# A change to a kernel

A Trainium2 kernel in raw Bass. Each change is traced through the code before it is run; then its result is given, and at the end why.

## The inputs

From the reference program:

~~~python
D_MODEL = 1024
BATCH = 1
SEQ = 1024
DEPTH = 1
CHUNK = 64
RET_HEADS = 8
RET_DQK = 64
RET_DV = 128
SB_HEADS = 8
SB_DH = 64
SB_BLOCK = 128
D_FF = 4 * D_MODEL
ROPE_BASE = 10000.0
EPS = 1e-6
RET_QK = RET_HEADS * RET_DQK
RET_V = RET_HEADS * RET_DV
SB_W = SB_HEADS * SB_DH
IN_SPLITS = (RET_QK, RET_QK, RET_V, RET_V, SB_W, SB_W, SB_W, D_MODEL, D_MODEL)
D_IN = 2 * RET_QK + 2 * RET_V + 3 * SB_W + 2 * D_MODEL
kernel_name = "hybrid_retention_stickbreaking_block"
_drawn_inputs = setup_inputs
def setup_inputs(seed: int = 0) -> dict:
    key = jax.random.key(seed)
    ks = jax.random.split(key, 18)
    nrm = jax.random.normal
    f32 = jnp.float32
    x = nrm(ks[0], (BATCH, SEQ, D_MODEL), f32)
    c = nrm(ks[1], (BATCH, D_MODEL), f32)
    offset = jax.random.randint(ks[2], (BATCH, 1), 0, 256, dtype=jnp.int32) * CHUNK
    positions = (offset + jnp.arange(SEQ, dtype=jnp.int32)[None, :]).astype(jnp.int32)
    ada_w = nrm(ks[3], (DEPTH, D_MODEL, 6 * D_MODEL), f32) * D_MODEL ** -0.5
    ada_b = 0.01 * nrm(ks[4], (DEPTH, 6 * D_MODEL), f32)
    pre_mix_g = 1.0 + 0.02 * nrm(ks[5], (DEPTH, D_MODEL), f32)
    post_mix_g = 1.0 + 0.02 * nrm(ks[6], (DEPTH, D_MODEL), f32)
    pre_ffn_g = 1.0 + 0.02 * nrm(ks[7], (DEPTH, D_MODEL), f32)
    post_ffn_g = 1.0 + 0.02 * nrm(ks[8], (DEPTH, D_MODEL), f32)
    w_in = nrm(ks[9], (DEPTH, D_MODEL, D_IN), f32) * D_MODEL ** -0.5
    ret_gn_g = 1.0 + 0.02 * nrm(ks[10], (DEPTH, RET_V), f32)
    w_ret_branch = nrm(ks[11], (DEPTH, RET_V, D_MODEL), f32) * RET_V ** -0.5
    w_sb_branch = nrm(ks[12], (DEPTH, SB_W, D_MODEL), f32) * SB_W ** -0.5
    w_out = nrm(ks[13], (DEPTH, D_MODEL, D_MODEL), f32) * D_MODEL ** -0.5
    w_ff1 = nrm(ks[14], (DEPTH, D_MODEL, D_FF), f32) * D_MODEL ** -0.5
    w_ff2 = nrm(ks[15], (DEPTH, D_FF, D_MODEL), f32) * D_FF ** -0.5
    return {"x": x, "c": c, "positions": positions, "ada_w": ada_w, "ada_b": ada_b,
            "pre_mix_g": pre_mix_g, "post_mix_g": post_mix_g, "pre_ffn_g": pre_ffn_g,
            "post_ffn_g": post_ffn_g, "w_in": w_in, "ret_gn_g": ret_gn_g,
            "w_ret_branch": w_ret_branch, "w_sb_branch": w_sb_branch, "w_out": w_out,
            "w_ff1": w_ff1, "w_ff2": w_ff2}
def setup_inputs(seed=0):
    import zlib
    import numpy as np
    out = dict(_drawn_inputs(seed))
    spreads = {}
    factors = {'ada_b': 3.199,
     'pre_mix_g': 3.441,
     'post_mix_g': 4.805,
     'pre_ffn_g': 53.121,
     'post_ffn_g': 81.11,
     'ret_gn_g': 60.729}
    for name, (base, spread) in spreads.items():
        noise = np.random.default_rng([zlib.crc32(name.encode()), seed]).standard_normal(out[name].shape)
        drawn = base * np.exp(spread * noise) if base else spread * noise
        out[name] = __import__('jax').numpy.asarray(drawn.astype(out[name].dtype))
    for name, factor in factors.items():
        out[name] = (out[name] * factor).astype(out[name].dtype)
    return out
~~~

## The kernel

This version passes the check below. Parts that the changes do not touch are left out, as marked.

~~~python
import math
from contextlib import ExitStack
import numpy as np
import concourse.bass as bass
from concourse import mybir
P = 128
D = 1024
S = 1024
T = S // P
KC = D // P
HALF = 512
CHUNK = 64
# ... lines 13 to 19 left out
GATE_G, GATE_TILES = 2, 16
RET_G, RET_TILES = 4, 18
# ... lines 22 to 27 left out
PC_MERGE = PC_GATE + 3 * GATE_G
# ... lines 29 to 31 left out
PIECES = PC_RET + 3 * RET_G
TL_STICK = 1
TL_GATE = TL_STICK + STICK_G * STICK_TILES
TL_RET = TL_GATE + GATE_G * GATE_TILES
TL_MERGE = TL_RET + RET_G * RET_TILES
# ... lines 37 to 40 left out
EA_RET = EA_GATE + 8 * GATE_G
EA_MERGE = EA_RET + 8 * RET_G
# ... lines 43 to 45 left out
EV_RET = EV_GATE + 8 * GATE_G
EV_MERGE = EV_RET + 12 * RET_G
# ... lines 48 to 51 left out
RAW_RET = RAW_GATE + 6 * GATE_G
# ... lines 53 to 116 left out
SUM_USE = (2, 0, 1, 3)
RING_X, RING_A, RING_B = range(3)
SUM_SLOTS = ((RING_X, RING_A, RING_B, RING_X), (RING_A, RING_B, RING_X, RING_A), (RING_B, RING_X, RING_A, RING_B), (RING_X, RING_A, RING_X, RING_A))
RING_AT = (((2, 6), (0, 4)), ((6, 6), (4, 4)), ((6, 6), (4, 4)), ((6, 6), None))
def sum_turn(g, j):
    return sum(row.count(SUM_SLOTS[g][j]) for row in SUM_SLOTS[:g]) + SUM_SLOTS[g][:j + 1].count(SUM_SLOTS[g][j])
# ... lines 123 to 139 left out
def build_block(nc, x, wstream, ada, ada_rows, smalls, pos, ident, maskd, dprime, adab, postg, out, m1_dram, mods, x2_dram, ops, aops):
# ... lines 141 to 144 left out
    with ctx:
# ... lines 146 to 212 left out
        with ExitStack() as c:
            sbt_lo = sb("sbt_lo", [P, 4, S], f32r, c)
            m1s = sb("m1s", [P, KC, S], f32, c)
            sbt_hi = sb("sbt_hi", [P, 4, S], f32r, c)
            sb("gate_gap", [P, 2, HALF], f32, c)
            acc = sb("acc", [P, 4, 2, HALF], f32, c)
# ... lines 219 to 224 left out
                vr = sb("vr", [P, T, 256], f32, c2)
# ... lines 226 to 257 left out
        def sum_ring(g, j, part):
            slot = SUM_SLOTS[g][j]
            if slot == RING_X:
                return extra[:, part, :, :].rearrange("p k n -> p (k n)")
            c = RING_AT[g][slot - 1][part]
            return (r_hi, r_lo)[part][:, c:c + 2, :].rearrange("p a n -> p (a n)")
# ... lines 264 to 277 left out
            return ps[:, (6, 7, 0, 1)[j], :]
        def branch_bank(j):
            return ps[:, (4, 5, 2, 3)[j], :]
        def ada_bank(v, hv):
            return px[0:1, (0, 2, 0, 0)[v] + hv, :]
        def tile_bank(n):
            return ps[:, n, :] if n < 2 else ps[:, 3, :] if n % 2 == 0 else ps[:, 7, :]
        def z_bank(x, w):
            return ps[:, x % 3, 0:w]
        smalls_in, masks_in, n1_recip, x_rows_in, c_ready = sem("smalls_in"), sem("masks_in"), sem("n1_recip"), [sem(f"x_rows_in{n}") for n in range(6)], sem("c_ready")
        raw_full = [sem("raw_full0"), sem("raw_full1")]
        zero_set = sem("zero_set")
        w_split, stick_whi, out_whi = sem("w_split"), sem("stick_whi"), sem("out_whi")
        gemm_done = sem("gemm_done")
        ev_act, ev_dve = sem("ev_act"), sem("ev_dve")
        ada_sum, n1_sc = sem("ada_sum"), sem("n1_sc")
        ada_acc, ada_row_in = sem("ada_acc"), [sem(f"ada_row_in{n}") for n in range(ADA_RING)]
        ada_mm, ada_ev, mods_out = sem("ada_mm"), sem("ada_ev"), sem("mods_out")
        act_own, dve_own = sem("act_own"), sem("dve_own")
        ang_ready, trig_done = sem("ang_ready"), sem("trig_done")
        n1_root, n1_x, n1_tr, n1_split = sem("n1_root"), sem("n1_x"), sem("n1_tr"), sem("n1_split")
        ada_in = [sem(f"ada_in{n}") for n in range(ADA_V + 1)]
        qk_low, ada_half = sem("qk_low"), sem("ada_half")
        z_done, sg_done, scan_done, a_done = sem("z_done"), sem("sg_done"), sem("scan_done"), sem("a_done")
        at_tr, at_ready, av_done = sem("at_tr"), sem("at_ready"), sem("av_done")
        sbt_ready, sbt_split, pad_set = sem("sbt_ready"), sem("sbt_split"), sem("pad_set")
        m1_out, m1_in, cols_in, cols_ready = sem("m1_out"), sem("m1_in"), sem("cols_in"), sem("cols_ready")
        dp_in, rot_done, qk_tr, qkT_ready = [sem("dp_in0"), sem("dp_in1")], sem("rot_done"), sem("qk_tr"), sem("qkT_ready")
        as_val, as_hi, as_out = sem("as_val"), sem("as_hi"), sem("as_out")
        ret_raw, rr_in = [sem("ret_raw0"), sem("ret_raw1")], [sem("rr_in_x"), sem("rr_in_a"), sem("rr_in_b")]
        ret_val, r_wsum, r_wph, r_whi, r_wlo, rot_part = sem("ret_val"), sem("r_wsum"), sem("r_wph"), sem("r_whi"), sem("r_wlo"), sem("rot_part")
        kdec_done, s_done, st_ready, kv_done = sem("kdec_done"), sem("s_done"), sem("st_ready"), sem("kv_done")
        state_done, o_done, o_copied = sem("state_done"), sem("o_done"), sem("o_copied")
        rvar_ready, rroot_done, rnorm_done = sem("rvar_ready"), sem("rroot_done"), sem("rnorm_done")
        sig_done, r_tr, r_gated, r_hi_done, r_lo_done = (
            sem("sig_done"), sem("r_tr"), sem("r_gated"), sem("r_hi_done"), sem("r_lo_done"))
        gl_mm, mix_hi, mix_lo = sem("gl_mm"), sem("mix_hi"), sem("mix_lo")
        rows_in, gtg_ready, x_in = sem("rows_in"), sem("gtg_ready"), [sem("x_in_lo"), sem("x_in_hi"), sem("x_in_last")]
        y_root, x2_root, x2_ready, x2_out, n2_x, n2_tr, n2_sc, n2_split = (
            sem("y_root"), sem("x2_root"), sem("x2_ready"), sem("x2_out"), sem("n2_x"), sem("n2_tr"), sem("n2_sc"), sem("n2_split"))
        ff_sq, ff_hi, ff_lo, ff_s = sem("ff_sq"), sem("ff_hi"), sem("ff_lo"), sem("ff_s")
        w2_in, ff_whi, ff_wlo, ff_t, ff_ev = [sem(f"w2_in{b}") for b in range(4)], sem("ff_whi"), sem("ff_wlo"), sem("ff_t"), sem("ff_ev")
        fin_root, fin_x2, fin_gain = sem("fin_root"), sem("fin_x2"), sem("fin_gain")
        fin_ready, out_done, rows2_in = sem("fin_ready"), sem("out_done"), sem("rows2_in")
        gtg2_ready = sem("gtg2_ready")
        t2_part, r_out, s_val, s_hi, s_out = sem("t2_part"), sem("r_out"), sem("s_val"), sem("s_hi"), [sem(f"s_out{n}") for n in range(3)]
        w1_in, w1_t, ring_in = [sem(f"w1_in{b}") for b in range(4)], sem("w1_t"), [sem(f"ring_in{n}") for n in range(3)]
        h_mm, h_copy, h_add, h_relu = sem("h_mm"), sem("h_copy"), sem("h_add"), sem("h_relu")
        block = ctx.enter_context(nc.Block())
        @block.sync
        def _(sp):
            def load(src, slot, after):
                if after is not None:
                    sp.wait_ge(*after)
                sp.dma_start(raw[:, slot, :], src).then_inc(raw_full[slot], 16)
            xv = x.rearrange("(t p) d -> p t d", p=P)
            def x_load(n, lo, hi):
                sp.dma_start(xs[:, (lo + 4) % T:(hi + 3) % T + 1, :], xv[:, lo:hi, :]).then_inc(x_rows_in[n], 16)
            def ada_load(n, lo, hi):
                sp.dma_start(ada_s[:, lo:hi, :], ada[lo:hi, :, :].rearrange("k p n -> p k n")).then_inc(ada_in[n], 16)
            sp.dma_start(sm[:, :], smalls[:, :]).then_inc(smalls_in, 16)
            sp.dma_start(pos_i[:, :], pos[:, :]).then_inc(smalls_in, 16)
            load(wstream[0, :, :], 0, None)
            load(wstream[1, :, :], 1, None)
            x_load(0, 0, 2)
            x_load(1, 2, 4)
            for n in range(ADA_V - 1):
                ada_load(n, 2 * n, 2 * n + 2)
            for n in range(ADA_V - 1, ADA_V + 1):
                ada_load(n, n + 7, n + 8)
            def piece_in(n):
                for h in range(2):
                    load(wstream[2 * n + h, :, :], h, (w_split, 4 * n + 2 * h - 2))
            def ada_rows_in(lo, hi):
                for m in range(lo, hi):
                    if m >= ADA_RING:
                        sp.wait_ge(ada_acc, m - ADA_RING + 1)
                    sp.dma_start(ada_r[:, m % ADA_RING, :], ada_rows[m, :, :]).then_inc(ada_row_in[m % ADA_RING], 16)
            piece_in(1)
            for n in range(2, 6):
# ... lines 358 to 383 stand in the diff
            ret_load(1, 0, B22, r_wlo, 1)
            ret_load(1, 0, B21, r_wsum, 2)
            b11_again(0)
            sums_load(0, 1, gemm_done, TL_RET)
            sums_load(0, 2, gemm_done, TL_RET)
            for g in range(RET_G):
                tl = TL_RET + RET_TILES * g
                if g:
                    ret_load(1, g, B22, r_wlo, 9 * g + 1)
                    ret_load(1, g, B21, r_wsum, 4 * g + 2)
                    b11_again(g)
# ... lines 395 to 409 stand in the diff
                    sums_load(g + 1, 2, gemm_done, tl + 14)
            sp.wait_ge(r_wlo, 9 * RET_G)
            with sp.Fori(PC_MERGE, PC_FF) as n:
                for slot in range(2):
                    load(wstream[ds(2 * n + slot, 1), :, :].rearrange("a p n -> (a p) n"), slot,
                         (w_split, 4 * n + 2 * slot - 2))
            def unit(g, j):
                return wstream[ds(2 * PC_FF + 8 * g + j, 1), :, :].rearrange("a p n -> (a p) n")
            def ff_second(g, b, after):
                sp.wait_ge(*after)
                sp.dma_start(w2[:, b, :], unit(g, 4 + b)).then_inc(w2_in[b], 16)
            for c in range(2):
                load(unit(0, c), c, (w_split, 4 * PC_FF - 2 + 2 * c))
            for c in range(2, 4):
                load(unit(0, c), c - 2, (ff_wlo, c - 1))
            sp.wait_ge(gemm_done, TL_FF)
            sp.dma_start(xb[:, 3, :], x.rearrange("(t p) d -> p t d", p=P)[:, 7, :]).then_inc(x_in[2], 16)
            for b in range(4):
                ff_second(0, b, (gemm_done, TL_FF))
            sp.wait_ge(n2_split, 32)
            for o, k, th in ((O_R11, 0, 0), (O_R12, 4, 0), (O_R22, 4, 1)):
                for part, a in enumerate((r_hi, r_lo)):
                    sp.dma_start(ops[o, :, part, :, :], a[:, k:k + 4, th * HALF:(th + 1) * HALF].bitcast(f32)).then_inc(r_out, 16)
            for c in range(2):
                load(unit(1, c), c, (ff_wlo, 2 + c + 1))
            for b, p in ((0, P5), (1, P7), (3, P3), (2, P2)):
                ff_second(1, b, (ff_wlo, 4 + p + 1))
            for c in range(2, 4):
                load(unit(1, c), c - 2, (ff_wlo, FF_UNITS + c - 1))
            def w1_load(g, b, *after):
                sp.wait_ge(*after)
                sp.dma_start(w1[b], unit(g, b)).then_inc(w1_in[b], 16)
            def ring_load(o, *after):
                sp.wait_ge(*after)
                sp.dma_start(ring[:, Q_RING[o], :, :, :].bitcast(f32), ops[o, :, :, :, :]).then_inc(ring_in[Q_RING[o]], 16)
            for b in range(2):
                w1_load(2, b, ff_wlo, FF_UNITS + 3 + b)
            for k in range(4):
                for pair, lo_done, to in ((0, 10, ops[O_S2:O_S3 + 1]), (1, 12, ops[O_S1:O_S4 + 1:2])):
                    slot = SUM_SLOT[2 * k + pair]
                    sp.wait_ge(s_val, 12 * k + lo_done)
                    for part, f in enumerate((f_hi, f_lo)):
                        sp.dma_start(to[:, :, part, k, :].rearrange("s p n -> p s n"), f[:, slot, :, :].bitcast(f32)).then_inc(s_out[slot], 16)
            sp.wait_ge(r_out, 16 * 6)
            for slot in range(3):
                sp.wait_ge(s_out[slot], 32 * SUM_SLOT.count(slot))
            for o in range(3):
                ring_load(o, gemm_done, TL_FF + FF_TILES + 8)
            for b in range(2, 4):
                w1_load(2, b, gemm_done, TL_FF + FF_TILES + 8)
            for b, p in ((0, P5), (1, P7), (3, P3), (2, P2)):
                ff_second(2, b, (ff_wlo, FF_UNITS + 4 + p + 1))
            def h_done(g, q):
                return h_mm, W_TILES * (g - FF_PLAIN) + 2 * q + 2
            with sp.Fori(FF_PLAIN, FF_G - 1) as g:
                wu = w_unit(g)
                sp.wait_ge(w1_t, 4 * (g - FF_PLAIN) + 1)
                w1_load(g + 1, 0, ff_wlo, wu + Q1 + 1)
                ring_load(3, *h_done(g, 0))
                ring_load(4, *h_done(g, 1))
                ring_load(5, *h_done(g, 2))
                w1_load(g + 1, 1, ff_wlo, wu + Q7 + 1)
                ring_load(6, *h_done(g, 3))
                ring_load(1, *h_done(g, 4))
                w1_load(g + 1, 2, ff_wlo, wu + Q4 + 1)
                ring_load(2, *h_done(g, 5))
                ring_load(0, *h_done(g, 6))
                w1_load(g + 1, 3, ff_wlo, wu + Q3 + 1)
                for b, p in ((0, P5), (1, P7), (3, P3), (2, P2)):
                    ff_second(g + 1, b, (ff_wlo, wu + 7 + p + 1))
            for o in range(3, 7):
                ring_load(o, *h_done(FF_G - 1, o - 3))
            sp.wait_ge(ff_wlo, w_unit(FF_G - 1) + Q3 + 1)
            sp.wait_ge(h_mm, h_done(FF_G - 1, Q4)[1])
            for th in range(2):
                sp.dma_start(rl_f[:, 4 * th:4 * th + 4, :], x2_dram[:, 4 * th:4 * th + 4, :]).then_inc(fin_x2, 16)
            ov = out.rearrange("(t p) d -> p t d", p=P)
            for n, t in enumerate(LAST_T[:-1]):
                sp.wait_ge(fin_ready, n + 1)
                sp.dma_start(ov[:, t, :], y[:, t, :]).then_inc(out_done, 16)
# ... lines 490 to 495 left out
        def _(pool):
# ... lines 497 to 527 left out
            for g in range(RET_G):
# ... lines 529 to 566 left out
            pool.wait_ge(rnorm_done, 16 * RET_G)
# ... lines 568 to 702 left out
        def _(pe):
# ... lines 704 to 712 left out
            def piece_T(n, slot, xh, xl, free, bank=lambda j: pg[:, j % 4, :], chunks=KC, cols=256, order=TT, after=None):
                pe.wait_ge(w_split, 4 * n + 4)
                for j, (m, th) in enumerate(order):
# ... lines 716 to 721 left out
                    if after:
                        after(j)
            def piece_N(n, slot, xh, xl, free, chunks=KC, cols=256, after=None, tiles=range(T), bank=lambda t: pg[:, t % 4, 0:256], ready=None):
                pe.wait_ge(w_split, 4 * n + 4)
                for t in tiles:
# ... lines 727 to 732 left out
                    if after:
                        after(t)
# ... lines 735 to 884 left out
            for g in range(GATE_G):
                ea, ev = EA_GATE + 8 * g, EV_GATE + 8 * g
                n = PC_GATE + 3 * g
                if g:
                    piece_T(n, g % 2, a_hi, a_lo, lambda j: (ev_dve, ev - 3 + j))
# ... lines 890 to 895 left out
                piece_T(n + 2, g % 2, sbt_hi, sbt_lo, lambda j: (ev_act, ea + j + 5) if j < 4 else (ev_dve, ev + j - 3),
                        chunks=4, cols=HALF, order=tuple((m, th) for m in range(4) for th in range(2)))
                ada_row(3 * g)
            def ret_group(g):
# ... lines 900 to 907 left out
                def bank_free(n, b):
                    return (None, (ev_dve, ev - 3 + b), (ev_dve, ev - 1 + b), (ev_act, ea + 1 + b), (ev_act, ea + 5 + b),
                            (ev_dve, ev + 1 + b), (ev_act, ea + 3 + b))[n]
                def ret_product(n):
# ... lines 912 to 914 left out
                    if o is not None:
                        j = SUM_USE.index(o)
                        sum_hi, sum_lo = (sum_ring(g, j, part_) for part_ in range(2))
                        pe.wait_ge(rr_in[SUM_SLOTS[g][j]], 32 * sum_turn(g, j))
# ... lines 919 to 958 left out
                for i in range(4):
                    qk_transposed(4 + i)
                    if i == 0:
                        pe.wait_ge(ev_dve, ev + 7)
                    g_steps(i, i + 1)
                pe.wait_ge(ev_dve, ev + 8)
# ... lines 965 to 999 left out
            for g in range(RET_G):
                ret_group(g)
            def last_r(j):
                for u in ((0, 1), (2,), (3,), ())[j]:
                    r_transposed(RET_G - 1, u)
            piece_T(PC_MERGE, 0, a_hi, a_lo, lambda j: None if j < 2 else (ev_dve, EV_MERGE - 5 + j), bank=gate_bank, after=last_r)
            pe.wait_ge(r_lo_done, 4 * RET_G)
            piece_T(PC_MERGE + 1, 1, r_hi, r_lo, lambda j: None if j < 2 else (ev_dve, EV_MERGE - 3 + j), bank=branch_bank)
            with pe.Fori(1, MERGE_G) as g:
                piece_T(PC_MERGE + 2 * g, 0, a_hi, a_lo, lambda j: (ev_act, EA_MERGE + 4 * g - 3 + j), bank=gate_bank)
                piece_T(PC_MERGE + 2 * g + 1, 1, r_hi, r_lo, lambda j: (ev_dve, EV_MERGE + 4 * g - 3 + j), bank=branch_bank)
# ... lines 1011 to 1019 left out
            for p in range(OUT_G):
                if p == 4:
                    pe.wait_ge(mix_lo, 10)
                def after(t):
# ... lines 1024 to 1027 left out
                piece_N(PC_OUT + p, p % 2, a_hi, a_lo,
                        lambda t: (ev_act, EA_OUT + 4 * p + t % 4 - 3) if p else (ev_act, EA_MERGE + 4 * MERGE_G - 1 + t) if t < 2
                        else (ev_dve, EV_MERGE + 4 * MERGE_G - 3 + t),
                        after=after, tiles=range(4 * (p // 4), 4 * (p // 4) + 4),
# ... lines 1032 to 1111 left out
            def ff_last(g):
                ev, tl = FF_EVS * g, w_tiles(g)
                hidden_products(g)
                for n in range(16):
# ... lines 1116 to 1119 left out
                    elif n < 8:
# ... lines 1121 to 1123 left out
                    for k in range(4):
# ... lines 1125 to 1131 left out
                        elif b == 0:
# ... lines 1133 to 1143 left out
        def _(act):
# ... lines 1145 to 1184 left out
            def high(n):
# ... lines 1186 to 1190 left out
                elif kind == "a":
                    m, th = TT[tok]
                    nc.scalar.activation(m1s[:, m, th * HALF:(th + 1) * HALF], bank, ACT.Sigmoid).then_inc(ev_act, 1)
# ... lines 1194 to 1196 left out
            def sums_high(k, pair):
                act.wait_ge(as_val, 12 * k + (5, 8)[pair])
                if 2 * k + pair:
                    act.wait_ge(as_out, 32 * (2 * k + pair))
                for n in range(2):
                    nc.scalar.activation(as_r[:, 4 + n, :], as_f[:, 2 * pair + n, :], ACT.Copy).then_inc(as_hi, 1)
            def sums_store(k, pair):
                parts = as_r[:, :, :].bitcast(f32).rearrange("p (a b) n -> p a b n", b=2)
                act.wait_ge(as_val, 12 * k + 10 + 2 * pair)
                for part, a in enumerate((pair, 2)):
                    act.dma_start(aops[2 * pair:2 * pair + 2, :, part, k, :].rearrange("o p n -> p o n"), parts[:, a, :, :]).then_inc(as_out, 16)
            late = None
            high(0)
            high(1)
            for u in CHUNKS_AFTER[1]:
                scale_x(u)
            for U in range(ALL_UNITS + 3):
                if U >= 3 and (U - 3) % N_UNITS in LAST_UNIT:
                    G, k = divmod(U - 3, N_UNITS)
                    i = UNITS[k][0]
                    act.wait_ge(av_done, T * G + i + 1)
                    nc.scalar.activation(sbt_f[:, G, i * P:(i + 1) * P], px[:, 2, 0:P], ACT.Copy).then_inc(sbt_ready, 1)
                if 2 <= U < ALL_UNITS + 2:
                    _, b0, b1, _ = UNITS[(U - 2) % N_UNITS]
                    w = (b1 - b0) * P
                    act.wait_ge(at_tr, 2 * (U - 1))
                    nc.scalar.activation(aT[:, :, 0:w], px[:, 0:2, 0:w], ACT.Copy).then_inc(at_ready, 1)
                if U < ALL_UNITS:
                    _, b0, b1, _ = UNITS[U % N_UNITS]
                    w = (b1 - b0) * P
                    for h in range(2):
                        z = z_bank(2 * U + h, w)
                        act.wait_ge(z_done, 2 * U + h + 1)
                        nc.scalar.activation(uu[:, U % 2, h, HALF - w:HALF], z, ACT.Sigmoid, scale=-1.0).then_inc(sg_done, 1)
                        nc.scalar.activation(sg[:, U % 2, h, 0:w], z, ACT.Sigmoid).then_inc(sg_done, 1)
                if late is not None:
                    piece_high(late, 1)
                    late = None
                for n, _, k1 in STICK_BESIDE.get(U, ()):
                    if k1 == KC:
                        high(n)
                        if n in SLOT_FREE:
                            piece_high(SLOT_FREE[n], 0)
                            if SLOT_FREE[n] == 2:
                                piece_high(2, 1)
                            else:
                                late = SLOT_FREE[n]
                    for u in CHUNKS_AFTER.get(n, ()):
                        scale_x(u)
                if U in SUM_HIGH:
                    sums_high(*SUM_HIGH[U])
                if U in SUM_STORE:
                    sums_store(*SUM_STORE[U])
            def row_out(v):
                act.wait_ge(ada_mm, 1 + v + 1)
                for hv in range(2):
                    nc.scalar.activation(acc[0:1, v, hv, :], ada_bank(v, hv), ACT.Copy).then_inc(ada_ev, 1)
                act.wait_ge(ada_ev, 2 + 2 * v + 2)
                act.dma_start(mods[v:v + 1, :], acc[0:1, v, :, :].rearrange("p a n -> p (a n)")).then_inc(mods_out, 16)
            for g in range(GATE_G):
                for j in range(8):
                    if g == 0 and j < 4:
                        continue
                    m, th = TT[j % 4]
                    act.wait_ge(gemm_done, TL_GATE + GATE_TILES * g + j + 1)
                    nc.scalar.activation(m1s[:, 4 * g + 2 * (j // 4) + m, th * HALF:(th + 1) * HALF],
                                         pg[:, j % 4, :], ACT.Sigmoid).then_inc(ev_act, 1)
                    if g and j == 1:
                        act.wait_ge(ev_dve, 8)
                        act.dma_start(m1_dram[:, 0:4, :], m1s[:, 0:4, :]).then_inc(m1_out, 16)
                    if g and j in (3, 7):
                        row_out(1 + j // 4)
                row_out(3 * g)
            def columns_in():
                with nc.allow_non_contiguous_dma(reason="two short vectors, one value per partition"):
                    act.dma_start(scale2[:, :], mods[1, :].rearrange("(c p) -> p c", p=P)).then_inc(cols_in, 16)
                    act.dma_start(shift2[:, :], mods[2, :].rearrange("(c p) -> p c", p=P)).then_inc(cols_in, 16)
            def ret_high(slot, src, *waits):
                for w in waits:
                    act.wait_ge(*w)
                nc.scalar.activation(w_hi4[:, slot, :], src, ACT.Copy).then_inc(r_whi, 1)
            def ret_copy(dst, bank, done):
                act.wait_ge(gemm_done, done)
                nc.scalar.activation(dst.rearrange("p t n -> p (t n)"), ps[:, bank, :], ACT.Copy).then_inc(ev_act, 1)
            def r_high(g, u):
                th, h = divmod(u, 2)
                act.wait_ge(r_gated, 4 * g + u + 1)
                nc.scalar.activation(r_hi[:, 2 * g + h, th * HALF:(th + 1) * HALF], wide[:, u % 2, :], ACT.Copy).then_inc(r_hi_done, 1)
            def ret_group(g):
                tl = TL_RET + RET_TILES * g
                act.dma_start(dp[:, g % 2, :, :], dprime[g, :, :, :]).then_inc(dp_in[g % 2], 16)
                s0, s1, s2, s3 = RET_SLOT[g]
# ... lines 1289 to 1296 stand in the diff
                    r_high(g - 1, 1)
                ret_high(s0, w_val[:, s3, :], (r_wsum, 4 * g + 3), (gemm_done, tl + 2))
                if g:
                    r_high(g - 1, 2)
                    r_high(g - 1, 3)
                for b in range(2):
                    ret_copy(qk[:, 2 * b:2 * b + 2, :], RX + b, tl + 1 + b)
                for b in range(2):
                    ret_copy(vr[:, 4 + 2 * b:6 + 2 * b, :], RY + b, tl + 3 + b)
                ret_high(s1, w_val[:, s1, :], (r_wsum, 4 * g + 4))
                ret_high(s2, raw[:, 1, :], (ret_raw[1], 16 * (5 * g + 4)), (gemm_done, tl + 6))
                for b in range(2):
                    ret_copy(vr[:, 2 * b:2 * b + 2, :], RX + b, tl + 7 + b)
                ret_high(s0, raw[:, 0, :], (ret_raw[0], 16 * (2 * g + 2)), (gemm_done, tl + 8))
# ... lines 1311 to 1316 stand in the diff
                    for h in range(2):
                        part = qk[:, i, P + 64 * h:P + 64 * h + 64]
                        last = nc.scalar.activation(part, part, ACT.Copy, scale=sm[:, C_KDEC + 2 * g + h:C_KDEC + 2 * g + h + 1])
                    last.then_inc(kdec_done, 1)
                for i in range(T):
                    act.wait_ge(o_done, 8 * g + i + 1)
                    nc.scalar.activation(qk[:, i, :].rearrange("p (h n) -> p h n", h=2),
                                         o_banks, ACT.Copy).then_inc(o_copied, 1)
                if g == 0:
                    columns_in()
                act.wait_ge(rvar_ready, 2 * g + 2)
                nc.scalar.activation(tiny[:, 48:64], tiny[:, 32:48], ACT.Sqrt).then_inc(rroot_done, 1)
                for j in range(4):
                    act.wait_ge(gemm_done, tl + 14 + j + 1)
                    if j >= 2:
                        act.wait_ge(ev_dve, EV_RET + 12 * g + 8 + j - 1)
                    nc.scalar.activation(wide[:, j % 2, :], pg[:, j % 4, :], ACT.Sigmoid).then_inc(sig_done, 1)
            for g in range(RET_G):
                ret_group(g)
            for u in range(4):
                r_high(RET_G - 1, u)
            act.wait_ge(r_lo_done, 4 * RET_G)
            act.dma_start(m1[:, :, :], m1_dram[:, :, :]).then_inc(m1_in, 16)
            with act.Fori(0, MERGE_G) as g:
                for j in range(4):
                    act.wait_ge(gemm_done, TL_MERGE + MERGE_TILES * g + j + 1)
                    act.wait_ge(gl_mm, 4 * g + j + 1)
                    nc.scalar.activation(gate[:, j % 2, :], gate_bank(j), ACT.Sigmoid).then_inc(ev_act, 1)
            act.wait_ge(gemm_done, TL_MERGE + MERGE_TILES * (MERGE_G - 1) + 4)
            for u, (c, cols) in enumerate(MIX):
                act.wait_ge(gl_mm, 2 + (12 if u < 6 else 14 if u < 8 else 16))
                nc.scalar.activation(a_hi[:, c, cols], m1[:, c, cols], ACT.Copy).then_inc(mix_hi, 1)
            act.wait_ge(gemm_done, TL_OUT)
            xv = x.rearrange("(t p) d -> p t d", p=P)
            act.dma_start(gtg1, halves(mods[0:1, :].broadcast_to([P, D]))).then_inc(rows_in, 16)
            act.dma_start(x_hi[:, 0:2, :], halves(adab[2:3, :].broadcast_to([P, D]))).then_inc(rows_in, 16)
            act.dma_start(x_hi[:, 2:4, :], halves(postg[0:1, :].broadcast_to([P, D]))).then_inc(rows_in, 16)
            for q in range(4):
                act.dma_start(x_lo[:, 2 * q:2 * q + 2, :], halves(xv[:, q, :])).then_inc(x_in[0], 16)
            scratch = gate[:, :, :].rearrange("p a n -> p (a n)")
            def root_mean_square(src, mean, root, sem, squares=scratch):
                own(nc.scalar.activation(squares, src, ACT.Square, scale=D ** -0.5, accum_out=mean))
                nc.scalar.activation(root, mean, ACT.Sqrt, bias=tiny[:, 91:92]).then_inc(sem, 1)
            def square_y(t):
                act.wait_ge(ev_act, EA_OUT + (16 if t < 4 else 29 + t - 4))
                root_mean_square(y[:, t, :], tiny[:, t:t + 1], tiny[:, 16 + t:17 + t], y_root)
            def square_x2(t):
                act.wait_ge(x2_ready, t + 1)
                act.dma_start(x2_dram[:, t, :], y[:, t, :]).then_inc(x2_out, 16)
                root_mean_square(y[:, t, :], tiny[:, 8 + t:9 + t], tiny[:, 24 + t:25 + t], x2_root)
            def scale_h2(u):
                c = u % KC
                act.wait_ge(n2_tr, u + 1)
                nc.scalar.activation(px[:, u % 4, :], px[:, u % 4, :], ACT.Identity, bias=shift2[:, c:c + 1],
                                     scale=scale2[:, c:c + 1]).then_inc(n2_sc, 1)
            def out_high(j, h):
                act.wait_ge(raw_full[h], 16 * (RAW_OUT // 2 + j + 1))
                act.wait_ge(gemm_done, TL_OUT + OUT_TILES * (j - 1))
                nc.scalar.activation(w_hi[:, j % 2, h * RAW:(h + 1) * RAW], raw[:, h, :], ACT.Copy).then_inc(out_whi, 1)
            def ff_high(c):
                act.wait_ge(raw_full[c % 2], 16 * (RAW_FF // 2 + c // 2 + 1))
                act.wait_ge(gemm_done, TL_FF - 4 if c < 2 else TL_FF)
                nc.scalar.activation(w_hi4[:, c, :], raw[:, c % 2, :], ACT.Copy).then_inc(ff_whi, 1)
            act.wait_ge(cols_ready, 1)
            for e in range(OUT_TILES * OUT_G):
                p, q = divmod(e % 16, 4)
                idx = e - 16
                act.wait_ge(gemm_done, TL_OUT + e + 1)
                if e % 16 == 0:
                    act.wait_ge(mix_lo, 6 if e == 0 else 10)
                nc.scalar.activation(y[:, 4 * (e // 16) + q, p * 256:(p + 1) * 256], pg[:, e % 4, 0:256], ACT.Copy).then_inc(ev_act, 1)
                if idx == -1:
                    act.wait_ge(gtg_ready, 1)
                    for t in range(4, 7):
                        act.dma_start(x_hi[:, 2 * t - 8:2 * t - 6, :], halves(xv[:, t, :])).then_inc(x_in[1], 16)
                if 0 <= idx < 4:
                    square_y(idx)
                if 2 <= idx < 6:
                    square_x2(idx - 2)
                if 15 <= e < 25 and e % 4 in (3, 0):
# ... lines 1397 to 1599 left out
        def _(dve):
# ... lines 1601 to 1672 left out
            def a_sums(k, start, end):
                def step(n, out_, in0, in1, op, after=0):
                    if after:
                        dve.wait_ge(as_val, 12 * k + after)
# ... lines 1677 to 1681 left out
                for n in range(start, end):
                    if n == 0:
                        if k:
                            dve.wait_ge(as_out, 64 * k)
                        step(1, x1, h11, l11, ALU.add)
                    elif n == 1:
                        step(2, x3, x1, h21, ALU.subtract, 1)
                    elif n == 2:
                        step(3, x3, x3, l21, ALU.subtract, 2)
                    elif n == 3:
                        step(4, x2_, h22, x3, ALU.subtract, 3)
                    elif n == 4:
                        step(5, x2_, x2_, l22, ALU.add, 4)
                    elif n == 5:
                        step(6, x1, x2_, x1, ALU.add, 5)
                    elif n == 6:
                        step(7, x4, h12, x2_, ALU.subtract)
                    elif n == 7:
# ... lines 1700 to 1744 left out
            def ada_step(m):
# ... lines 1746 to 1748 left out
                for e in range(2):
# ... lines 1750 to 1753 left out
                    elif n:
# ... lines 1755 to 1761 left out
            for g in range(GATE_G):
                for m in range(12, 28) if g else range(4):
                    ada_step(m)
                for j in range(8):
                    m, th = divmod(j, 2)
                    dst = m1s[:, 4 * g + m, th * HALF:(th + 1) * HALF]
                    dve.wait_ge(gemm_done, TL_GATE + GATE_TILES * g + 8 + j + 1)
                    dve.wait_ge(ev_act, EA_GATE + 8 * g + 8)
                    V.tensor_tensor(dst, pg[:, j % 4, :], dst, ALU.mult).then_inc(ev_dve, 1)
                    if j < 4 or not g:
                        ada_step((28 if g else 4) + j)
            dve.wait_ge(mods_out, 16 * 4)
            def ret_group(g, sub, it):
# ... lines 1775 to 1790 left out
                def add_bank(dst, bank, op, n, *after):
                    flat = dst.rearrange("p t n -> p (t n)")
                    for w in after:
                        dve.wait_ge(*w)
                    V.tensor_tensor(flat, flat, ps[:, bank, :], op).then_inc(ev_dve, 1)
                    dve.wait_ge(ev_dve, ev + n)
# ... lines 1797 to 1855 left out
                for j in range(4):
                    m, th = TT[j]
                    dve.wait_ge(sig_done, 4 * g + j + 1)
                    V.scalar_tensor_tensor(gT[:, m, th * HALF:(th + 1) * HALF], pg[:, j % 4, :], sm[:, ds(C_GN + 2 * g + m, 1)],
                                           wide[:, j % 2, :], ALU.mult, ALU.mult).then_inc(ev_dve, 1)
# ... lines 1861 to 1866 left out
                dve.wait_ge(m1_out, 32)
                for u in range(4):
                    th, h = divmod(u, 2)
                    dve.wait_ge(r_tr, 4 * g + u + 1)
                    if u == 0:
                        dve.wait_ge(ev_dve, ev + 12)
# ... lines 1873 to 1879 left out
            with dve.Fori(0, RET_G // 2) as it:
# ... lines 1881 to 1883 left out
            own.leave(RET_G // 2)
            def merge(g, after=None):
                for j in range(4):
# ... lines 1887 to 1891 left out
                    V.tensor_tensor(gate[:, j % 2, :], branch_bank(j), gate[:, j % 2, :], ALU.mult).then_inc(ev_dve, 1)
                    dve.wait_ge(ev_dve, EV_MERGE + 4 * g + j + 1)
                    V.tensor_tensor(dst, dst, gate[:, j % 2, :], ALU.add).then_inc(gl_mm, 1)
                    if after:
                        after(j)
# ... lines 1897 to 1973 left out
            def operand_sums(k, start=0, end=12):
                def step(n, out_, in0, in1, op, after=0):
                    if after:
                        dve.wait_ge(s_val, 12 * k + after)
# ... lines 1978 to 1988 left out
                for n in range(start, end):
# ... lines 1990 to 1992 left out
                    elif n == 1:
                        step(2, x3, tmp, h21, ALU.subtract, 1)
                    elif n == 2:
                        step(3, x3, x3, l21, ALU.subtract, 2)
                    elif n == 3:
                        step(4, x2_, h22, x3, ALU.subtract, 3)
                    elif n == 4:
                        step(5, x2_, x2_, l22, ALU.add, 4)
                    elif n == 5:
                        slot_free(2 * k + 1)
                        step(6, x1, x2_, tmp, ALU.add, 5)
                    elif n == 6:
                        step(7, x4, h12, x2_, ALU.subtract)
                    elif n == 7:
# ... lines 2007 to 2161 left out
def weight_pieces(w_in, w_ret, w_sb, w_out, w_ff1, w_ff2):
# ... lines 2163 to 2173 left out
    for g in range(GATE_G):
# ... lines 2175 to 2187 left out
    for g in range(RET_G):
# ... lines 2189 to 2193 left out
def decay_tables():
# ... lines 2195 to 2201 left out
    dp = (dp * RET_DK ** -0.5).reshape(RET_G, 2, P, P).transpose(0, 2, 1, 3)
    kdec = np.exp((P - 1.0 - n)[:, None] * lg[None, :]) * RET_DK ** -0.5
    chunk = np.exp(P * lg)[2 * np.arange(RET_G)[None, :] + (n[:, None] // 64)]
    f = lambda a: np.ascontiguousarray(a, dtype=np.float32)
    return f(dp), f(kdec), f(row ** 2), f(row), f(chunk)
def kernel(x, c, positions, ada_w, ada_b, pre_mix_g, post_mix_g, pre_ffn_g, post_ffn_g,
# ... lines 2208 to 2237 left out
    for name, shape in (("m1_dram", (P, KC, S)), ("mods", (4, D)), ("x2_dram", (P, T, D)), ("ops", (7, P, 2, 4, HALF)),
                        ("aops", (4, P, 2, 4, HALF))):
# ... lines 2240 to 2243 left out
~~~

## The check

Each version is built for the chip and then run in the instruction-level simulator with its race detector on. The run must end, and the outputs must be finite and agree with the reference within bounds. A version can fail by a data race, a semaphore race, a deadlock, NaN or inf, wrong values, a read of memory that it has not written, or a refusal by the build. The simulator fills memory that was never written with NaN and refuses most reads of bytes that still belong to an earlier tile.

## Change 1, to the kernel above

~~~diff
--- before.py
+++ after.py
@@ -358,26 +358,26 @@
                 x_load(n, n + 2, n + 3)
             for n in range(2, PC_GATE + 3):
                 piece_in(n)
+            def sums_load(g, j, *after):
+                sp.wait_ge(*after)
+                for part in (1, 0):
+                    sp.dma_start(sum_ring(g, j, part).bitcast(f32),
+                                 aops[SUM_USE[j], :, part, :, :].rearrange("p k n -> p (k n)")).then_inc(rr_in[SUM_SLOTS[g][j]], 16)
             sp.wait_ge(as_out, 32 * 8)
             ada_rows_in(0, 6)
             piece_in(PC_GATE + 3)
             ada_rows_in(6, 12)
             piece_in(PC_GATE + 4)
+            sums_load(0, 0, as_out, 32 * 8)
             ada_rows_in(12, 19)
             piece_in(PC_GATE + 5)
             ada_rows_in(19, 26)
             def ret_load(slot, g, j, *after):
                 sp.wait_ge(*after)
                 sp.dma_start(raw[:, slot, :], wstream[2 * PC_RET + 6 * g + j, :, :]).then_inc(ret_raw[slot], 16)
-            def sums_load(g, j, *after):
-                sp.wait_ge(*after)
-                for part in (1, 0):
-                    sp.dma_start(sum_ring(g, j, part).bitcast(f32),
-                                 aops[SUM_USE[j], :, part, :, :].rearrange("p k n -> p (k n)")).then_inc(rr_in[SUM_SLOTS[g][j]], 16)
             def b11_again(g):
                 sp.wait_ge(gemm_done, TL_RET + RET_TILES * g)
                 sp.dma_start(w_val[:, RET_SLOT[g][3], :], wstream[2 * PC_RET + 6 * g + B11, :, :]).then_inc(ret_val, 16)
-            sums_load(0, 0, as_out, 32 * 8)
             ret_load(0, 0, B12, w_split, 4 * PC_MERGE - 2)
             ret_load(1, 0, B11, w_split, 4 * PC_MERGE)
             ada_rows_in(26, 32)
@@ -395,15 +395,15 @@
                 sums_load(g, 3 if g < 3 else 2, gemm_done, tl + 4)
                 ret_load(1, g, B22, r_wsum, 4 * g + 4)
                 ret_load(0, g, BGA, r_wlo, 9 * g + 5)
-                if g == 0:
-                    sp.wait_ge(m1_out, 32)
-                if g + 1 < RET_G:
+                if g + 1 == RET_G:
+                    sums_load(g, 3, gemm_done, tl + 8)
+                elif g:
                     sums_load(g + 1, 0, gemm_done, tl + 8)
-                else:
-                    sums_load(g, 3, gemm_done, tl + 8)
                 ret_load(1, g, BGB, r_wlo, 9 * g + 7)
                 if g + 1 < RET_G:
                     ret_load(0, g + 1, B12, r_wlo, 9 * g + 8)
+                    if g == 0:
+                        sums_load(g + 1, 0, m1_out, 32)
                     sums_load(g + 1, 1, gemm_done, tl + 10)
                     ret_load(1, g + 1, B11, r_wlo, 9 * g + 9)
                 if g + 2 < RET_G:
@@ -1289,8 +1289,6 @@
                 ret_high(s2, raw[:, 1, :], (ret_raw[1], 16 * (5 * g + 3)), (gemm_done, tl))
                 ret_high(s3, raw[:, 0, :], (r_wsum, 4 * g + 2))
                 if g == 0:
-                    act.wait_ge(ev_dve, 8 * GATE_G)
-                    act.dma_start(m1_dram[:, 4:8, :], m1s[:, 4:8, :]).then_inc(m1_out, 16)
                     act.wait_ge(mods_out, 16 * 4)
                 if g:
                     r_high(g - 1, 0)
@@ -1311,6 +1309,9 @@
                 for b in range(2):
                     ret_copy(qk[:, 4 + 2 * b:6 + 2 * b, :], RX + b, tl + 9 + b)
                 ret_high(s3, raw[:, 1, :], (ret_raw[1], 16 * (5 * g + 5)), (gemm_done, tl + 10))
+                if g == 0:
+                    act.wait_ge(ev_dve, 8 * GATE_G)
+                    act.dma_start(m1_dram[:, 4:8, :], m1s[:, 4:8, :]).then_inc(m1_out, 16)
                 for i in range(T):
                     act.wait_ge(qk_tr, 8 * g + i + 1)
                     nc.scalar.activation(qkT[:, i, :], px[:, i % 2, 0:256], ACT.Copy).then_inc(qkT_ready, 1)
~~~

### Trace

1. Hunks in order.
   - SP: `def sums_load` moves up, and `sums_load(0, 0, as_out, 32 * 8)` now runs after `piece_in(PC_GATE + 4)`. It touches `extra` (RING_X), `aops` and `rr_in[0]`.
   - SP, ret loop: the g=0 wait `m1_out, 32` moves behind the loads of BGB and the next B12. The g=0 call of `sums_load(1, 0)` now waits on `m1_out` 32, not on `gemm_done` tl+8.
   - ACT: the `ev_dve` wait and the store of `m1s[:, 4:8, :]` leave the start of group 0.
   - ACT: the same two lines return after the BGB `ret_high`, before the qkT copies.

2. Early `sums_load(0, 0)`: is `aops` complete? Each `sums_store` adds two increments of 16, and there are eight stores, so 256 is the full total. The SP already waits for `as_out, 32 * 8` before `ada_rows_in(0, 6)`. The Trainium skill says the full DMA increment means the data has landed. The source is closed.

3. Is `extra` free at the earlier point? Its declaration is left out. The old call preceded `ada_rows_in(26, 32)`, while `acc` and `ada_r` were still live, so that order already demanded separation from both.
   What is lost is `piece_in(PC_GATE + 5)` and the row waits up to 26. What remains is the last wait of `piece_in(PC_GATE + 4)`, `w_split` at 4*(PC_GATE+4), plus `ada_acc` at 12 - ADA_RING.
   A 16 KiB stick-phase buffer such as `sbt_f` could be an overlay. `ada_step(4 + j)` follows the gate multiply j of group 0, which waits for `gemm_done` TL_GATE+8+j+1, a product of `sbt_hi` and `sbt_lo`. If ADA_RING is three, `ada_acc` 9 puts the multiply j=4, hence both `th` halves of the split, ahead of the call. The constant and the placement of `extra` are left out, so this stays a residual risk and not a finding.

4. Ring counts: does `rr_in` still match? RING_X gets (0,0) and then (0,3): 32, then 64. `sum_turn(0, 0)` is 1 and `sum_turn(0, 3)` is 2. (1,0) uses RING_A with turn 2, after (0,1) with turn 1. The order within each slot is unchanged.

5. Branches of the SP loop. g=0: neither arm of the if/elif runs; BGB, B12, then `sums_load(1, 0, m1_out, 32)`, then (1,1). g=1: the `elif g` arm runs `sums_load(2, 0, gemm_done, tl + 8)`, as before. g=2 gives (3,0). g=3 gives (3,3). No load is lost or doubled.

6. Does (1,0) overwrite live data without the tl+8 wait? It writes `r_hi[:, 6:8]` and `r_lo[:, 6:8]`; the old RING_A of group 0 held `r_hi[:, 2:4]` and `r_lo[:, 6:8]`. `m1_out` 32 needs the second store, which ACT issues only after `ret_high(s3, ..., (gemm_done, tl + 10))`. So `gemm_done` is at least tl+10, stronger than tl+8. Closed.

7. Deadlock? ACT needs `ret_raw[1]` at 80 before its store. Group 0 slot-1 loads are B11, B22, B21, B22, BGB: the fifth makes 80. BGB now stands before the SP's `m1_out` wait, and B12 needs only `r_wlo` 8, while the BGB split is the ninth. The `ev_dve` total 8 * GATE_G comes from the gate loop, already past. Had BGB stayed behind the wait, the cycle would close; it does not.

8. Is `m1s[:, 4:8]` overwritten before the later store reads it? Old BGB was behind `m1_out` 32, so ACT's qkT writes were ordered after the store by that chain; now they follow only its issue. The declarations put `sbt_lo` (4 rows), `m1s` (8), `sbt_hi` (4) in a line. RING_AT for group 0 uses `r_hi` 0:4 and `r_lo` 4:8 with only `gemm_done, TL_RET`, which fits `r_hi` and `r_lo` laid over those sixteen rows. Then `m1s[4:8]` is `r_lo[0:4]`, and `m1s[2:4]` is `r_hi[6:8]`. The group 0 `r_lo` writes come after `dve.wait_ge(m1_out, 32)`. The loads (1,0) and (1,1) into `r_hi` come after the SP's wait. `vr` and `qk` were written after the mere issue of the old store too, with no `m1_out` wait on ACT. The qkT address is left out; the inferred layout keeps it off these rows.

9. Does the removed early `ev_dve` wait protect anything else? The ACT copies still wait on `gemm_done`, and PE's `bank_free` waits on `ev_dve` for reused banks. `mods_out` 64 still guards `acc`. ACT's second `m1_out` DMA is legal SBUF to DRAM, and the final `m1_dram` read comes after group 3.

10. No printed line yields a fault. The riskiest new access is `sums_load(1, 0)` into `r_hi[:, 6:8]`, closed by `m1_out, 32` behind the tl+10 copy; the unseen addresses of `extra` and `qkT` hold the remaining doubt. The forecast is a pass.

Verdict before the run: it passes the check (chance of passing: 80 in 100).

### Result

The version passed the check. It also gave the right result on a Trainium2 chip.

## Why change 1 passed

A near version failed with a data race:

~~~text
RaceCondition: Single-core race (core 0)
WRITE(vr) without proper synchronization with prior op READ(acc) that updates mods_out to 64, but this WRITE only waited on mods_out >= 0. The prior op is SDMA packets on HWDGE queue of Activation (qActDynamicHW) engines 0 (#22 on engine 0).
Prior Instruction I-10585 : ACT DMACopy wait:S[ada_ev]>=10 out=[dt.float32@mods_set+3072:[[1024, 1], [1, 1024]]] in=[dt.float32@acc_set+3072:[[4096, 1], [1, 1024]]] queue=qActDynamicHW mode=Copy oob_is_err=True cce_op=AluOpType.bypass single_packet=False ant_dge_precooked=True  update:S[mods_out]+=16
[cut]
~~~

From that version to this one:

~~~diff
--- before.py
+++ after.py
@@ -1289,4 +1289,6 @@
                 ret_high(s2, raw[:, 1, :], (ret_raw[1], 16 * (5 * g + 3)), (gemm_done, tl))
                 ret_high(s3, raw[:, 0, :], (r_wsum, 4 * g + 2))
+                if g == 0:
+                    act.wait_ge(mods_out, 16 * 4)
                 if g:
                     r_high(g - 1, 0)
@@ -1311,5 +1313,4 @@
                     act.wait_ge(ev_dve, 8 * GATE_G)
                     act.dma_start(m1_dram[:, 4:8, :], m1s[:, 4:8, :]).then_inc(m1_out, 16)
-                    act.wait_ge(mods_out, 16 * 4)
                 for i in range(T):
                     act.wait_ge(qk_tr, 8 * g + i + 1)
~~~

The store of `m1s[:, 4:8, :]` could move late in group 0 because the `mods_out` wait did not move with it. `act.wait_ge(mods_out, 16 * 4)` stays under the first `if g == 0:`, ahead of ACT's copies into `vr`.

The near version put that wait behind the moved store, after the `vr` copies. Its message names `WRITE(vr)` against `READ(acc)` by I-10585: the output is at offset 3072 of `mods` and the wait is `ada_ev` 10, which fits `row_out(3)`, whose wait is 2 + 2*3 + 2. That DMA brings `mods_out` to 64, while the write had waited for 0. The message thus shows that `vr` and `acc` share bytes. The writer's id is cut; likely it is ACT's `ret_copy(vr[:, 2 * b:2 * b + 2, :], ...)`, since DVE has its own `mods_out` wait before its groups.

ACT issues the row DMA itself, but issue is not completion: per the DMA page only the full semaphore count says that the transfer is done. The wait before the copies is that order.

The moved store has its own guards: the SP's `sums_load(g + 1, 0, m1_out, 32)` holds back the `r_hi`/`r_lo` ring loads from group 1 on (those of group 0 wait only for `gemm_done, TL_RET`), and DVE waits on `m1_out` 32. BGB no longer sits behind `m1_out`, so ACT's wait for its fifth slot-1 load does not close a cycle.

The trace in hindsight. The forecast was right. Steps 6 and 7 decided the moved store: `m1_out` 32 now implies `gemm_done` of at least tl+10, and the fifth slot-1 load, 80, no longer waits for it. Both recount.

The near version's hazard gets only a clause in step 9, "`mods_out` 64 still guards `acc`". That is true, but the trace never names `vr` as the later writer, and step 10 calls the `sums_load(1, 0)` write the riskiest.

Step 3 rested on a guessed ADA_RING and the unprinted place of `extra`; step 8 on an inferred layout of `r_hi`, `r_lo` and `qkT`. The passing run found no race there under the simulator's detector; the chip run gave the right result, which does not prove the absence of a race.

To carry over. When a DMA store is moved later within an engine's stream, check each wait that stood beside it for itself: a semaphore wait guarding another buffer's reuse, here `mods_out` for the bytes of `acc` that `vr` takes over, must stay ahead of the first overwriting instruction.
